# A change to a kernel

A Trainium2 kernel in raw Bass. Each change is traced through the code before it is run; then its result is given, and at the end why.

## The inputs

From the reference program:

~~~python
D_MODEL = 1024
BATCH = 1
SEQ = 512
DEPTH = 2
N_A_LAYERS = DEPTH // 2
N_B_LAYERS = DEPTH - N_A_LAYERS
D_FF = 4 * D_MODEL
NORM_EPS = 1e-6
NEG = -1e30
DIFF_HEAD_DIM = 64
DIFF_HEADS = D_MODEL // (2 * DIFF_HEAD_DIM)
Q_BLOCK = 128
REL_BUCKETS = 32
REL_MAX_DIST = 128
REL_HEADS = 2 * DIFF_HEADS
NSA_HEAD_DIM = 64
NSA_HEADS = D_MODEL // NSA_HEAD_DIM
NSA_KV_HEADS = 4
NSA_GROUP = NSA_HEADS // NSA_KV_HEADS
CMP_LEN = 32
CMP_STRIDE = 16
CMP_HIDDEN = 256
SLC_LEN = 64
SLC_TOPK = 16
SLC_FORCED_LOCAL = 2
FORCE_BONUS = 1e4
WINDOW = 512
NSA_Q_BLOCK = 32
NSA_IN_COLS = NSA_HEADS * NSA_HEAD_DIM + 3 * NSA_HEADS
KV_COLS = 6 * NSA_KV_HEADS * NSA_HEAD_DIM
N_A = DEPTH // 2
N_B = DEPTH - N_A
PLE_DIM = 256
EPS = 1e-6
ROPE_THETA = 10000.0
A_HEADS = 4
A_DQK = 128
A_DV = 256
A_QK = A_HEADS * A_DQK
A_VW = A_HEADS * A_DV
A_CONV = 4
A_CHUNK = 64
A_COLS = 2 * A_QK + 3 * A_VW + 2 * A_HEADS
B_KV_HEADS = 4
B_HD = 128
DILATED_GROUPS = ((128, 1), (512, 4), (2048, 16))
def setup_inputs(seed=0):
    out = dict(first_inputs(seed))
    for name, value in second_inputs(seed + 1).items():
        if name != "x":
            out[name + "_2"] = value
    return out
def setup_inputs(seed=0):
    import zlib
    import numpy as np
    out = dict(_drawn_inputs(seed))
    spreads = {}
    factors = {'attn_norm': 5.327,
     'mlp_norm': 2.79,
     'a_subln': 6.844,
     'kv_ada_b': 6.995,
     'kv_norm': 8.0,
     'cmp_pos': 4.37,
     'final_norm': 2.691,
     'norm_kv_2': 4.522,
     'knorm_2': 8.0,
     'norm_b_2': 4.578,
     'qnorm_b_2': 8.0,
     'ple_norm_2': 5.075}
    for name, (base, spread) in spreads.items():
        noise = np.random.default_rng([zlib.crc32(name.encode()), seed]).standard_normal(out[name].shape)
        drawn = base * np.exp(spread * noise) if base else spread * noise
        out[name] = __import__('jax').numpy.asarray(drawn.astype(out[name].dtype))
    for name, factor in factors.items():
        out[name] = (out[name] * factor).astype(out[name].dtype)
    return out
~~~

## The kernel

This version passes the check below. Parts that the changes do not touch are left out, as marked.

~~~python
import math
from contextlib import ExitStack
import numpy as np
import concourse.bass as bass
from concourse import mybir
F32 = mybir.dt.float32
F32R = mybir.dt.float32r
ALU = mybir.AluOpType
ACT = mybir.ActivationFunctionType
AX = mybir.AxisListType
P = 128
T = 512
D = 1024
KC = D // P
# ... lines 15 to 23 left out
SCALE = HD ** -0.5
# ... lines 25 to 32 left out
HALF0 = {}
_n = 0
for _name, _c in STREAM:
    HALF0[_name] = _n
# ... lines 37 to 43 left out
COL0 = {}
_n = 0
for _name, _c in COLS:
    COL0[_name] = _n
# ... lines 48 to 137 left out
def place(nc, ctx):
# ... lines 139 to 141 left out
    ctx.enter_context(nc.sbuf_tensor("arena", [P, size // 4], F32))
    K = 1024
    reg = {}
    at = 0
# ... lines 146 to 272 left out
def program(nc, d, out):
    ctx = ExitStack()
    with ctx:
        sb = place(nc, ctx)
        x, hH, hL, raw, wH, wL, tmp, rstd = (sb[n] for n in ("x", "hH", "hL", "raw", "wH", "wL", "tmp", "rstd"))
        cols, mods, ident, one = sb["cols"], sb["mods"], sb["ident"], sb["one"]
        bank = ctx.enter_context(nc.psum_tensor("bank", [P, 8, T], F32))
        fscr = nc.dram_tensor("bias_rows", (HEADS, 640), F32, kind="Internal").ap()
        sems = {}
        def sem(name):
            if name not in sems:
                sems[name] = ctx.enter_context(nc.semaphore(name))
            return sems[name]
        raw_in = [sem(f"raw_in{i}") for i in range(2)]
        w_hi, w_lo = sem("w_hi"), sem("w_lo")
        half_used = sem("half_used")
        acc_free = [sem(f"acc_free{i}") for i in range(2)]
        ada_in = [sem(f"ada_in{i}") for i in range(2)]
        ada_used = sem("ada_used")
        par_in, x_in = sem("par_in"), sem("x_in")
        sq_done, stat_mm, ln_done, rstd_done = sem("sq_done"), sem("stat_mm"), sem("ln_done"), sem("rstd_done")
        tmp_done, hf_done, h_hi, h_lo = sem("tmp_done"), sem("hf_done"), sem("h_hi"), sem("h_lo")
        ready = sem("ready")
        silu_e, cb_ready = sem("silu_e"), sem("cb_ready")
        mod_ready = sem("mod_ready")
# ... lines 298 to 301 left out
        def col(name, c=0):
            return cols[:, COL0[name] + c:COL0[name] + c + 1]
        def mod(c):
            return mods[:, c:c + 1]
        def hi(act, n):
            act.wait_ge(raw_in[n % 2], 16 * (n // 2 + 1))
            if n >= 2:
                act.wait_ge(half_used, n - 1)
            act.activation(wH[:, n % 2, :], raw[:, n % 2, :], ACT.Copy).then_inc(w_hi, 1)
        def lo(dve, n):
            dve.wait_ge(w_hi, n + 1)
            dve.tensor_tensor(wL[:, n % 2, :], raw[:, n % 2, :], wH[:, n % 2, :].bitcast(F32),
                              ALU.subtract).then_inc(w_lo, 1)
        def acc_wait(pe, a):
            if a >= 2:
                pe.wait_ge(acc_free[a % 2], 4 * (a // 2))
        def evac(eng, a, m):
            return bank[:, 4 * (a % 2) + m, :], acc_free[a % 2]
        def three(pe, o, l, r, start, stop):
            pe.matmul(o, l[0], r[0], start=start, stop=False)
            pe.matmul(o, l[0], r[1], start=False, stop=False)
            return pe.matmul(o, l[1], r[0], start=False, stop=stop)
# ... lines 324 to 378 stand in the diff
            for c in range(KC):
                if c + 2 < KC:
                    if c >= 1:
# ... lines 382 to 398 stand in the diff
        def xw_evac(a0):
            def w(eng, c):
# ... lines 401 to 409 stand in the diff
                dve.scalar_tensor_tensor(out=x[:, c0 + m, :], in0=o, scalar=gate(c0 + m), in1=x[:, c0 + m, :],
                                         op0=ALU.mult, op1=ALU.add).then_inc(freed, 1)
        def ada_sum(dve, slot, dst):
            return dve.tensor_tensor_reduce(slot, slot, sb["cb"][:, :], 1.0, 0.0, ALU.mult, ALU.add, dst)
        def ada_dve(dve, k, dst=None):
            j = k - ADA_FIRST
            dve.wait_ge(ada_in[j % 2], 16 * (j // 2 + 1))
            ada_sum(dve, sb["adab"][:, j % 2, :], mod(k) if dst is None else dst).then_inc(ada_used, 1)
# ... lines 418 to 428 left out
        block = ctx.enter_context(nc.Block())
        A_TILE = {"a_in": 0, "a_out": 6, "mlp0": 8, "kv": 24, "b_in": 27, "b_out": 29, "mlp1": 31, "m_in": 47,
# ... lines 431 to 544 left out
        def diff_act(act):
# ... lines 546 to 575 left out
            def tail(i, r):
                act.wait_ge(y_t, 2 * i + r + 1)
                act.activation(hH[:, 4 * r:4 * r + 4, i * P:(i + 1) * P],
                               bank[:, 7, :].rearrange("p (h q) -> p h q", h=4), ACT.Copy,
                               scale=one[:, 3:4]).then_inc(y_hi, 1)
# ... lines 581 to 594 left out
        hid_hi, hid_sq, hid_lo = sem("hid_hi"), sem("hid_sq"), sem("hid_lo")
        aH, aL, relu = sb["aH"], sb["aL"], sb["relu"]
        mst = sem("mst")
        def mlp_pe(pe, layer, hbase):
            n0, a0, b0 = HALF0[f"mlp{layer}"], A_TILE[f"mlp{layer}"], 4 * KC * layer
# ... lines 600 to 609 stand in the diff
                                pe.wait_ge(h_lo, hbase - KC + k + 1)
# ... lines 611 to 631 stand in the diff
                        act.wait_ge(hid_lo, g * 8 + (b0 + 4))
                    for m in range(4):
                        act.activation(relu[:, m, :], bank[:, 4 * st + m, :], ACT.Relu).then_inc(acc_free[st], 1)
# ... lines 635 to 672 stand in the diff
                for nn in range(8):
                    n = n0 + nn + 2
                    sp.wait_ge(w_lo, g * 8 + (n - 1))
                    sp.dma_start(raw[:, n % 2, :], d["wts"][bass.ds(g * 8 + n, 1)].rearrange("o p n -> (o p) n"))\
                        .then_inc(raw_in[n % 2], 16)
                    if layer == 0:
                        for r in range(2):
                            c = 2 * nn + r
                            sp.wait_ge(ada_used, g * 16 + (32 + c - 1))
# ... lines 682 to 687 stand in the diff
            dve.wait_ge(mod_ready, step + 1)
        def mod_scale(dve, c0, gain):
            g = COL0[gain[0]] + gain[1]
            dve.scalar_tensor_tensor(out=mods[:, c0:c0 + KC], in0=mods[:, c0:c0 + KC], scalar=1.0,
                                     in1=cols[:, g:g + KC], op0=ALU.add, op1=ALU.mult).then_inc(mod_ready, 1)
# ... lines 693 to 729 left out
        def act_first(act):
            for name, dst in (("cols", cols[:, :]), ("ident", ident[:, :]), ("oh", sb["oh"][:, :]),
# ... lines 732 to 734 left out
                else:
# ... lines 736 to 742 stand in the diff
                act.activation(sb["frow"][:, r * T:r * T + w], bank[0:HEADS, 6 + r, 0:w], ACT.Copy,
                               scale=1.0 / SCALE).then_inc(f_row, 1)
            act.wait_ge(lam_s, 2)
            act.activation(cc[:, 0, 2:4], cc[:, 0, 0:2], ACT.Exp).then_inc(lam_e, 1)
# ... lines 747 to 753 stand in the diff
                hi(act, 2 * a + 2)
                hi(act, 2 * a + 3)
                act.wait_ge(half_used, 2 * a + 2)
# ... lines 757 to 761 left out
                if a == 3:
                    for h in range(HEADS):
                        act.wait_ge(bt_mm, h + 1)
                        act.activation(sb["bt"][:, h, :], bank[:, h % 4, :], ACT.Copy).then_inc(bt_out, 1)
# ... lines 766 to 778 stand in the diff
                dve.memset(dst, value).then_inc(ready, 1)
            dve.memset(sb["mstage"][:, :], 0.0).then_inc(mst, 1)
            dve.wait_ge(silu_e, 1)
            ce, cb = sb["ce"][:, :], sb["cb"][:, :]
            dve.tensor_scalar(ce, ce, 1.0, None, ALU.add).then_inc(cb_ready, 1)
            dve.wait_ge(cb_ready, 1)
            dve.reciprocal(ce, ce).then_inc(cb_ready, 1)
# ... lines 786 to 791 stand in the diff
                    for r in range(2):
                        l = sb["lamb"]
                        dve.tensor_tensor_reduce(l[:, 2 * r, :], l[:, 2 * r, :], l[:, 2 * r + 1, :], 1.0, 0.0,
                                                 ALU.mult, ALU.add, cc[:, 0, r:r + 1]).then_inc(lam_s, 1)
# ... lines 796 to 802 left out
                for k in range(4):
                    ada_sum(dve, sb[f"ada{g // 2}"][:, 4 * (g % 2) + k, :], mod(4 * g + k)).then_inc(ada_pre, 1)
            lo(dve, 1)
# ... lines 806 to 812 stand in the diff
                ada_dve(dve, 17 + 2 * n)
            diff_dve(dve)
            dve.wait_ge(ada_used, 24)
# ... lines 816 to 832 stand in the diff
            pe.wait_ge(par_in, 96)
            pe.matmul(bank[0:HEADS, 6, :], sb["rb"][:, :], sb["oh"][:, 0:T], start=True, stop=True).then_inc(f_mm, 1)
            pe.matmul(bank[0:HEADS, 7, 0:P], sb["rb"][:, :], sb["oh"][:, T:640], start=True, stop=True).then_inc(f_mm, 1)
            for a in range(6):
# ... lines 837 to 845 left out
                tile_mm(pe, a, 2 * a, tok=a >= 4, hbase=0 if a == 0 else None)
# ... lines 847 to 854 stand in the diff
# ... lines 855 to 857 left out
        kv2, kd, vB, gx, gt, gate = (sb[n] for n in ("kv2", "kd", "vB", "gx", "gt", "gate"))
# ... lines 859 to 938 left out
        SCORED = [sum(len(x[3]) for x in UNITS[:u + 1]) for u in range(UN)]
# ... lines 940 to 1174 left out
        def sp_second(sp):
            for n in range(N_KV + 2, HALF0["mlp1"] + 2):
# ... lines 1177 to 1179 left out
                        sp.dma_start(sb[name].ap(), d[name]).then_inc(par3_in, 16)
# ... lines 1181 to 1189 stand in the diff
                hi(act, n + 3)
                act.wait_ge(half_used, n + 2)
                if a < 26:
                    spread(act, a, kv2 if a == 24 else kd, 1 if a == 24 else 0)
                else:
# ... lines 1195 to 1201 stand in the diff
            hi(act, N_C1)
            hi(act, N_C1 + 1)
# ... lines 1204 to 1220 left out
            act.activation(sB[0:48, 0, :], bank[0:48, 6, :], ACT.Copy).then_inc(g_e, 1)
            act.wait_ge(g_mm, 2)
            act.activation(gate[:, :, :, :].rearrange("p t h b -> p t (h b)"),
# ... lines 1224 to 1243 stand in the diff
            dve.wait_ge(par2_in, 64)
            for j in range(2):
                dve.wait_ge(ada_in[j], 16 * (ADA_ALL - ADA_FIRST) // 2)
            dve.wait_ge(acc_free[0], 4 * 13)
# ... lines 1248 to 1254 stand in the diff
            flat_dve(dve, 1)
            gelu_dve(dve, 0)
            lo(dve, N_C1)
# ... lines 1258 to 1279 left out
            dve.tensor_scalar(gate[:, :, :, :], gate[:, :, :, :], 1.0, None, ALU.add).then_inc(g_ready, 1)
            dve.wait_ge(g_ready, 1)
# ... lines 1282 to 1299 stand in the diff
            for a in (24, 25, 26):
                tile_mm(pe, a, N_KV + 2 * (a - 24), tok=a == 26, hbase=16 if a == 24 else None)
# ... lines 1302 to 1318 left out
            pe.wait_ge(acc_free[0], 4 * 15)
# ... lines 1320 to 1327 stand in the diff
        gm_hi, gm_lo, gg_mm = sem("gm_hi"), sem("gm_lo"), sem("gg_mm")
# ... lines 1329 to 1549 left out
        p_in, p_hi, p_lo, ple_x = (sem(n) for n in (
# ... lines 1551 to 1567 left out
        def ple_dve(dve, l, a, n):
# ... lines 1569 to 1579 left out
            for t in range(2):
# ... lines 1581 to 1584 left out
                for m in range(4):
# ... lines 1586 to 1591 stand in the diff
            pe.wait_ge(p_lo, l + 1)
            pe.wait_ge(w_lo, n + 5)
# ... lines 1594 to 1601 left out
        def sp_third(sp):
            for n in range(N_MI + 2, HALF0["kv2"] + 2):
                if n == N_MO + 2:
                    sp.wait_ge(y_lo, 16 + 8)
                    sp.dma_start(pF[:, :, :], d["p"][0]).then_inc(p_in, 16)
# ... lines 1607 to 1617 stand in the diff
                hi(act, n + 2)
                hi(act, n + 3)
                act.wait_ge(half_used, n + 2)
# ... lines 1621 to 1623 left out
                for m in range(4):
# ... lines 1625 to 1635 left out
                    else:
# ... lines 1637 to 1640 left out
                        act.activation(tmp[:, q % 3, :], o, ACT.Sigmoid).then_inc(zz_e, 1)
                if a == 54:
# ... lines 1643 to 1660 stand in the diff
            for a in range(47, 55):
                n = N_MI + 2 * (a - 47)
                lo(dve, n + 2)
# ... lines 1664 to 1674 left out
                for m in range(4):
# ... lines 1676 to 1678 left out
                    dve.tensor_tensor(zM[:, m, w], o, tmp[:, q % 3, :], ALU.mult).then_inc(freed, 1)
# ... lines 1680 to 1692 stand in the diff
            tile_mm(pe, 47, N_MI, hbase=40)
            for a in range(48, 55):
# ... lines 1695 to 1697 left out
                tile_mm(pe, a, N_MI + 2 * (a - 47), tok=a >= 49)
            pe.wait_ge(acc_free[0], 4 * 28)
            m_rows_pe(pe)
# ... lines 1701 to 1708 stand in the diff
            "rp", "hn_cp", "hn_sq", "hn_mm", "hn_ex", "hn_y"))
# ... lines 1710 to 1944 left out
        def act_fourth(act):
            def split2(a, n):
# ... lines 1947 to 1954 stand in the diff
            head_stat(act, 0)
# ... lines 1956 to 1962 stand in the diff
# ... lines 1963 to 1976 left out
# ... lines 1977 to 1984 stand in the diff
            for tab, g in (("rpK", "knorm"), ("rpQ", "qnorm")):
# ... lines 1986 to 1999 stand in the diff
                if t >= 2:
                    head_dve(dve, t - 1)
            lo(dve, N_DI + 8)
# ... lines 2003 to 2009 left out
# ... lines 2010 to 2019 stand in the diff
            tile_mm(pe, 61, N_K2, hbase=56)
            tile_mm(pe, 62, N_K2 + 2, tok=True)
# ... lines 2022 to 2031 left out
            for a in (67, 68):
# ... lines 2033 to 2045 stand in the diff
# ... lines 2046 to 2048 left out
            sp_fourth(sp)
# ... lines 2050 to 2061 stand in the diff
            dve_fourth(dve)
        @block.tensor
# ... lines 2064 to 2079 left out
~~~

## The check

Each version is built for the chip and then run in the instruction-level simulator with its race detector on. The run must end, and the outputs must be finite and agree with the reference within bounds. A version can fail by a data race, a semaphore race, a deadlock, NaN or inf, wrong values, a read of memory that it has not written, or a refusal by the build. The simulator fills memory that was never written with NaN and refuses most reads of bytes that still belong to an earlier tile. The race detector takes semaphore waits and drains, with what follows from them, as order. Queue order serves between TensorE's matmuls and transposes, except in the row-tile case below; on another engine it does not order a compute instruction's write after an earlier compute instruction's read, whatever the distance. It also counts as data races, when nothing orders them, two engines on one PSUM bank and 32-partition quadrant, reads included; two matmuls from different row tiles of one tiling mode into one bank and quadrant; and two Pool instructions in which different Q7 cores both read or both write the same 16 partitions, the cores being counted from each operand's start partition. A wait on an engine's compute instruction covers its earlier compute instructions. Most reads of SBUF or PSUM bytes last written under another tensor's name are refused, padding included.

## Change 1, to the kernel above

~~~diff
--- before.py
+++ after.py
@@ -324,55 +324,82 @@
         def wpart(s, k, c0, n, width=512):
             a = k * width + c0
             return wH[:, s, a:a + n], wL[:, s, a:a + n]
-        def tile_mm(pe, a, n0, xs=None, tok=False, hbase=None, between=None):
-            xh, xl = xs or (hH, hL)
+        def tile_mm(pe, a, n0, tok=False, hbase=None):
+            def block(j, kk, m):
+                s, k = (n0 + j) % 2, 4 * j + kk
+                if tok:
+                    l = (hH[:, k, m * P:(m + 1) * P], hL[:, k, m * P:(m + 1) * P])
+                    r = wpart(s, kk, 0, 512)
+                else:
+                    l, r = wpart(s, kk, m * P, P), (hH[:, k, :], hL[:, k, :])
+                return three(pe, bank[:, 4 * (a % 2) + m, :], l, r, k == 0, k == KC - 1)
             acc_wait(pe, a)
             for j in range(2):
                 pe.wait_ge(w_lo, n0 + j + 1)
-                s = (n0 + j) % 2
+                if j == 1 and a in DONE0:
+                    for m in range(4):
+                        for kk in range(4):
+                            last = block(j, kk, m)
+                        if m < 3:
+                            last.then_inc(m_done, 1)
+                    last.then_inc(half_used, 1)
+                    continue
                 for kk in range(4):
-                    k = 4 * j + kk
                     if hbase is not None:
-                        pe.wait_ge(h_lo, hbase + k + 1)
+                        pe.wait_ge(h_lo, hbase + 4 * j + kk + 1)
                     for m in range(4):
-                        o = bank[:, 4 * (a % 2) + m, :]
-                        if tok:
-                            l = (xh[:, k, m * P:(m + 1) * P], xl[:, k, m * P:(m + 1) * P])
-                            r = wpart(s, kk, 0, 512)
-                        else:
-                            l, r = wpart(s, kk, m * P, P), (xh[:, k, :], xl[:, k, :])
-                        last = three(pe, o, l, r, k == 0, k == KC - 1)
+                        last = block(j, kk, m)
                 last.then_inc(half_used, 1)
-                if j == 0 and between:
-                    between()
-        def stats_act(act, s, xwait, next_a, chunks=range(KC)):
+        DONE0 = {7: 0, 30: 15, 56: 30, 68: 33}
+        MLP_DONE0 = (3, 18)
+        m_done = sem("m_done")
+        def bank_done(eng, d0, m, used):
+            if m < 3:
+                eng.wait_ge(m_done, d0 + m + 1)
+            else:
+                eng.wait_ge(half_used, used)
+        sq_sum = sem("sq_sum")
+        def sq_slot(c):
+            return tmp[:, 0 if c == 0 else 1 + c % 2, :]
+        def sq_act(act, s, xwait, chunks):
             for c in chunks:
-                q = KC * s + c
                 xwait(act, c)
                 if c >= 3:
-                    act.wait_ge(stat_mm, q - 2)
-                act.activation(tmp[:, c % 3, :], x[:, c, :], ACT.Square).then_inc(sq_done, 1)
-            if c < KC - 1:
-                return
-            act.wait_ge(stat_mm, KC * s + KC)
+                    act.wait_ge(sq_sum, 6 * s + c - 2)
+                act.activation(sq_slot(c), x[:, c, :], ACT.Square).then_inc(sq_done, 1)
+        def sq_dve(dve, s, chunks):
+            for c in chunks:
+                dve.wait_ge(sq_done, KC * s + c + 1)
+                if c >= 2:
+                    dve.wait_ge(sq_sum, 6 * s + c - 1)
+                dve.tensor_tensor(sq_slot(0), sq_slot(0), sq_slot(c), ALU.add).then_inc(sq_sum, 1)
+        def stats_pe(pe, s, next_a):
+            acc_wait(pe, next_a)
+            if s == 0:
+                pe.wait_ge(ready, 4)
+            o = bank[:, 4 * (next_a % 2), :]
+            pe.wait_ge(sq_sum, 6 * s + 6)
+            pe.matmul(o, sb["mean"][:, :], sq_slot(0), start=True, stop=False)
+            pe.wait_ge(sq_done, KC * s + KC)
+            pe.matmul(o, sb["mean"][:, :], sq_slot(KC - 1), start=False, stop=True).then_inc(stat_mm, 1)
+        def rstd_act(act, s, next_a):
+            act.wait_ge(stat_mm, s + 1)
             act.activation(rstd[:, :], bank[:, 4 * (next_a % 2), :], ACT.Ln, bias=one[:, 1:2]).then_inc(ln_done, 1)
             act.wait_ge(ln_done, s + 1)
             act.activation(rstd[:, :], rstd[:, :], ACT.Exp, scale=-0.5).then_inc(rstd_done, 1)
-        def stats_pe(pe, s, next_a, chunks=range(KC)):
-            acc_wait(pe, next_a)
-            if s == 0:
-                pe.wait_ge(ready, 4)
-            for c in chunks:
-                pe.wait_ge(sq_done, KC * s + c + 1)
-                pe.matmul(bank[:, 4 * (next_a % 2), :], sb["mean"][:, :], tmp[:, c % 3, :],
-                          start=(c == 0), stop=(c == KC - 1)).then_inc(stat_mm, 1)
-        def apply_dve(dve, p, s):
+        def apply_dve(dve, p, s, scale, shift, mid=None):
             def product(c):
-                dve.tensor_tensor(tmp[:, c % 3, :], x[:, c, :], rstd[:, :], ALU.mult).then_inc(tmp_done, 1)
+                dve.scalar_tensor_tensor(out=tmp[:, c % 3, :], in0=x[:, c, :], scalar=scale(c), in1=rstd[:, :],
+                                         op0=ALU.mult, op1=ALU.mult).then_inc(tmp_done, 1)
             def rest(c):
                 dve.wait_ge(h_hi, KC * p + c + 1)
-                dve.tensor_tensor(hL[:, c, :], tmp[:, c % 3, :], hH[:, c, :].bitcast(F32),
-                                  ALU.subtract).then_inc(h_lo, 1)
+                if shift is None:
+                    dve.tensor_tensor(hL[:, c, :], tmp[:, c % 3, :], hH[:, c, :].bitcast(F32),
+                                      ALU.subtract).then_inc(h_lo, 1)
+                else:
+                    dve.scalar_tensor_tensor(out=hL[:, c, :], in0=tmp[:, c % 3, :], scalar=shift(c),
+                                             in1=hH[:, c, :].bitcast(F32), op0=ALU.add,
+                                             op1=ALU.subtract).then_inc(h_lo, 1)
             dve.wait_ge(rstd_done, s + 1)
             product(0)
             product(1)
@@ -382,17 +409,17 @@
                         dve.wait_ge(h_lo, KC * p + c)
                     product(c + 2)
                 rest(c)
-        def apply_act(act, p, scale, shift, free=None):
+                if c == 4 and mid:
+                    mid(dve)
+        def apply_act(act, p, shift, mid=None):
             for c in range(KC):
-                q = KC * p + c
-                act.wait_ge(tmp_done, q + 1)
-                b = shift(c) if shift else 0.0
-                act.activation(tmp[:, c % 3, :], tmp[:, c % 3, :], ACT.Identity, bias=b,
-                               scale=scale(c)).then_inc(hf_done, 1)
-                act.wait_ge(hf_done, q + 1)
-                if c == 0 and free:
-                    free(act)
-                act.activation(hH[:, c, :], tmp[:, c % 3, :], ACT.Copy).then_inc(h_hi, 1)
+                act.wait_ge(tmp_done, KC * p + c + 1)
+                if shift is None:
+                    act.activation(hH[:, c, :], tmp[:, c % 3, :], ACT.Copy).then_inc(h_hi, 1)
+                else:
+                    act.activation(hH[:, c, :], tmp[:, c % 3, :], ACT.Identity, bias=shift(c)).then_inc(h_hi, 1)
+                if c == 3 and mid:
+                    mid(act)
         EARLY, LATE = range(4), range(4, KC)
         def xw_loaded(eng, c):
             eng.wait_ge(x_in, 16)
@@ -401,9 +428,11 @@
                 a = a0 + c // 4
                 eng.wait_ge(acc_free[a % 2], 4 * (a // 2) + c % 4 + 1)
             return w
-        def residual_dve(dve, a, c0, gate):
+        def residual_dve(dve, a, c0, gate, each=None):
             for m in range(4):
                 o, freed = evac(dve, a, m)
+                if each:
+                    each(m)
                 if gate is None:
                     dve.tensor_tensor(x[:, c0 + m, :], o, x[:, c0 + m, :], ALU.add).then_inc(freed, 1)
                     continue
@@ -600,10 +629,22 @@
             with pe.Fori(0, 4) as g:
                 for q in range(4):
                     st = (a0 + q) % 2
+                    xs = (hH, hL) if q < 2 else (aH, aL)
+                    def block(j, kk, m):
+                        k = 4 * j + kk
+                        return three(pe, bank[:, 4 * st + m, :], wpart((n0 + j) % 2, kk, m * P, P),
+                                     (xs[0][:, k, :], xs[1][:, k, :]), k == 0, k == KC - 1)
                     pe.wait_ge(acc_free[st], g * 8 + 4 * ((a0 + q) // 2))
                     for j in range(2):
-                        nn = 2 * q + j
-                        pe.wait_ge(w_lo, g * 8 + (n0 + nn + 1))
+                        pe.wait_ge(w_lo, g * 8 + (n0 + 2 * q + j + 1))
+                        if q == 3 and j == 1:
+                            for m in range(4):
+                                for kk in range(4):
+                                    last = block(j, kk, m)
+                                if m < 3:
+                                    last.then_inc(m_done, 1)
+                            last.then_inc(half_used, 1)
+                            continue
                         for kk in range(4):
                             k = 4 * j + kk
                             if q == 0:
@@ -611,21 +652,30 @@
                             if q == 2:
                                 pe.wait_ge(hid_lo, g * 8 + (b0 + k + 1))
                             for m in range(4):
-                                xs = (hH, hL) if q < 2 else (aH, aL)
-                                last = three(pe, bank[:, 4 * st + m, :], wpart((n0 + nn) % 2, kk, m * P, P),
-                                             (xs[0][:, k, :], xs[1][:, k, :]), k == 0, k == KC - 1)
+                                last = block(j, kk, m)
                         last.then_inc(half_used, 1)
-        def mlp_act(act, layer):
+        def mlp_act(act, layer, s, next_a, finish):
             n0, a0, b0 = HALF0[f"mlp{layer}"], A_TILE[f"mlp{layer}"], 4 * KC * layer
-            with act.Fori(0, 4) as g:
+            def hi_ahead(g, n):
+                act.wait_ge(raw_in[n % 2], g * 64 + 16 * (n // 2 + 1))
+                act.wait_ge(half_used, g * 8 + (n - 1))
+                act.activation(wH[:, n % 2, :], raw[:, n % 2, :], ACT.Copy).then_inc(w_hi, 1)
+            def quarters(g, last):
                 for q in range(4):
-                    for j in range(2):
-                        n = n0 + 2 * q + j + 2
-                        act.wait_ge(raw_in[n % 2], g * 64 + 16 * (n // 2 + 1))
-                        act.wait_ge(half_used, g * 8 + (n - 1))
-                        act.activation(wH[:, n % 2, :], raw[:, n % 2, :], ACT.Copy).then_inc(w_hi, 1)
+                    if last and q == 3:
+                        sq_act(act, s, xw_evac(a0 + 14), EARLY)
+                        hi_ahead(g, n0 + 8)
+                        sq_act(act, s, xw_evac(a0 + 14), LATE)
+                        rstd_act(act, s, next_a)
+                        finish(lambda e: hi_ahead(g, n0 + 9))
+                        return
+                    hi_ahead(g, n0 + 2 * q + 2)
+                    hi_ahead(g, n0 + 2 * q + 3)
                     if q >= 2:
                         continue
+                    squares(g, q)
+            def squares(g, q):
+                if True:
                     st = (a0 + q) % 2
                     act.wait_ge(half_used, g * 8 + (n0 + 2 * q + 2))
                     if q == 1:
@@ -635,38 +685,74 @@
                     for m in range(4):
                         act.wait_ge(acc_free[st], g * 8 + (4 * ((a0 + q) // 2) + m + 1))
                         act.activation(aH[:, 4 * q + m, :], relu[:, m, :], ACT.Square).then_inc(hid_hi, 1)
-        def mlp_dve(dve, layer):
+            with act.Fori(0, 3) as g:
+                quarters(g, False)
+            quarters(3, True)
+        def mlp_dve(dve, layer, s, finish):
             n0, a0, b0 = HALF0[f"mlp{layer}"], A_TILE[f"mlp{layer}"], 4 * KC * layer
-            with dve.Fori(0, 4) as g:
-                def lo_ahead(n):
-                    dve.wait_ge(w_hi, g * 8 + (n + 1))
-                    dve.tensor_tensor(wL[:, n % 2, :], raw[:, n % 2, :], wH[:, n % 2, :].bitcast(F32),
-                                      ALU.subtract).then_inc(w_lo, 1)
+            def lo_ahead(g, n):
+                dve.wait_ge(w_hi, g * 8 + (n + 1))
+                dve.tensor_tensor(wL[:, n % 2, :], raw[:, n % 2, :], wH[:, n % 2, :].bitcast(F32),
+                                  ALU.subtract).then_inc(w_lo, 1)
+            def ada_sums(g, q):
+                for c in range(4 * q, 4 * q + 4):
+                    dve.wait_ge(ada_in[c % 2], g * 128 + 16 * ((32 + c) // 2 + 1))
+                    if c == 0:
+                        dve.wait_ge(mst, g + 1)
+                    ada_sum(dve, sb["adab"][:, c % 2, :], sb["mstage"][:, c:c + 1]).then_inc(ada_used, 1)
+            def ada_close(g, at):
+                dve.wait_ge(ada_used, g * 16 + 48)
+                dve.tensor_tensor(mods[:, at(48)], sb["mstage"][:, :], cols[:, at(COL0["ada_b"] + 48)],
+                                  ALU.add).then_inc(mst, 1)
+            def hidden(g, q):
+                for m in range(4):
+                    dve.wait_ge(hid_hi, g * 8 + (b0 + 4 * q + m + 1))
+                    dve.tensor_tensor(relu[:, m, :], relu[:, m, :], relu[:, m, :], ALU.mult).then_inc(hid_sq, 1)
+                for m in range(4):
+                    dve.wait_ge(hid_sq, g * 8 + (b0 + 4 * q + m + 1))
+                    dve.tensor_tensor(aL[:, 4 * q + m, :], relu[:, m, :], aH[:, 4 * q + m, :].bitcast(F32),
+                                      ALU.subtract).then_inc(hid_lo, 1)
+            def gate(c):
+                return mod(48 * layer + 40 + c)
+            def done(g, m):
+                if m < 3:
+                    dve.wait_ge(m_done, g * 3 + (MLP_DONE0[layer] + m + 1))
+                else:
+                    dve.wait_ge(half_used, g * 8 + (n0 + 8))
+            def quarters(g, last):
                 for q in range(4):
-                    lo_ahead(n0 + 2 * q + 2)
+                    if last and q == 3:
+                        if layer == 0:
+                            ada_sums(g, 3)
+                            ada_close(g, lambda b: slice(g * 16 + b, g * 16 + b + 16))
+                        lo_ahead(g, n0 + 8)
+                        def each(m):
+                            if m >= 2:
+                                sq_dve(dve, s, [m + 2])
+                            if m == 3:
+                                sq_dve(dve, s, [6])
+                            done(g, m)
+                        residual_dve(dve, a0 + 3, 4, gate, each)
+                        finish(lambda e: lo_ahead(g, n0 + 9))
+                        return
+                    lo_ahead(g, n0 + 2 * q + 2)
                     if layer == 0:
-                        for c in range(4 * q, 4 * q + 4):
-                            dve.wait_ge(ada_in[c % 2], g * 128 + 16 * ((32 + c) // 2 + 1))
-                            if c == 0:
-                                dve.wait_ge(mst, g + 1)
-                            ada_sum(dve, sb["adab"][:, c % 2, :], sb["mstage"][:, c:c + 1]).then_inc(ada_used, 1)
+                        ada_sums(g, q)
                     if q < 2:
-                        lo_ahead(n0 + 2 * q + 3)
-                        for m in range(4):
-                            dve.wait_ge(hid_hi, g * 8 + (b0 + 4 * q + m + 1))
-                            dve.tensor_tensor(relu[:, m, :], relu[:, m, :], relu[:, m, :], ALU.mult).then_inc(hid_sq, 1)
-                        for m in range(4):
-                            dve.wait_ge(hid_sq, g * 8 + (b0 + 4 * q + m + 1))
-                            dve.tensor_tensor(aL[:, 4 * q + m, :], relu[:, m, :], aH[:, 4 * q + m, :].bitcast(F32),
-                                              ALU.subtract).then_inc(hid_lo, 1)
+                        lo_ahead(g, n0 + 2 * q + 3)
+                        hidden(g, q)
                     else:
-                        dve.wait_ge(half_used, g * 8 + (n0 + 2 * q + 2))
-                        residual_dve(dve, a0 + q, 4 * (q - 2), lambda c: mod(48 * layer + 40 + c))
-                        lo_ahead(n0 + 2 * q + 3)
+                        if q == 2:
+                            dve.wait_ge(half_used, g * 8 + (n0 + 2 * q + 2))
+                        residual_dve(dve, a0 + q, 4 * (q - 2), gate, (lambda m: done(g, m)) if q == 3 else None)
+                        lo_ahead(g, n0 + 2 * q + 3)
+                        if last:
+                            sq_dve(dve, s, [1, 2, 3])
                 if layer == 0:
-                    dve.wait_ge(ada_used, g * 16 + 48)
-                    dve.tensor_tensor(mods[:, bass.ds(g * 16 + 48, 16)], sb["mstage"][:, :],
-                                      cols[:, bass.ds(g * 16 + (COL0["ada_b"] + 48), 16)], ALU.add).then_inc(mst, 1)
+                    ada_close(g, lambda b: bass.ds(g * 16 + b, 16))
+            with dve.Fori(0, 3) as g:
+                quarters(g, False)
+            quarters(3, True)
         def mlp_sp(sp, layer):
             n0 = HALF0[f"mlp{layer}"]
             with sp.Fori(0, 4) as g:
@@ -682,6 +768,14 @@
                             sp.dma_start(sb["adab"][:, c % 2, :],
                                          d["ada"][bass.ds(g * 16 + (48 + c), 1)].rearrange("o p n -> (o p) n"))\
                                 .then_inc(ada_in[c % 2], 16)
+        def second_tile(dve, s, a, gate, used):
+            def each(m):
+                if m >= 2:
+                    sq_dve(dve, s, [m + 2])
+                if m == 3:
+                    sq_dve(dve, s, [6])
+                bank_done(dve, DONE0[a], m, used)
+            residual_dve(dve, a, 4, gate, each)
         def mod_cols(dve, c0, n, step):
             dve.tensor_tensor(mods[:, c0:c0 + n], mods[:, c0:c0 + n], cols[:, COL0["ada_b"] + c0:COL0["ada_b"] + c0 + n],
                               ALU.add).then_inc(mod_ready, 1)
@@ -736,7 +830,8 @@
                     act.dma_start(dst, d[name]).then_inc(par_in, 16)
             act.wait_ge(cb_back, 16)
             act.activation(sb["ce"][:, :], sb["cb"][:, :], ACT.Exp, scale=-1.0).then_inc(silu_e, 1)
-            stats_act(act, 0, xw_loaded, 0)
+            sq_act(act, 0, xw_loaded, range(KC))
+            rstd_act(act, 0, 0)
             for r in range(2):
                 act.wait_ge(f_mm, r + 1)
                 w = (T, P)[r]
@@ -747,7 +842,7 @@
             hi(act, 0)
             hi(act, 1)
             act.wait_ge(mod_ready, 2)
-            apply_act(act, 0, lambda c: mod(8 + c), lambda c: mod(c))
+            apply_act(act, 0, lambda c: mod(c))
             act.wait_ge(f_out, 16)
             act.wait_ge(lam_ready, 2)
             for a in range(6):
@@ -766,13 +861,16 @@
             diff_act(act)
             hi(act, 14)
             hi(act, 15)
-            stats_act(act, 1, xw_evac(6), 8, EARLY)
+            sq_act(act, 1, xw_evac(6), EARLY)
             hi(act, 16)
-            hi(act, 17)
-            stats_act(act, 1, xw_evac(6), 8, LATE)
+            sq_act(act, 1, xw_evac(6), LATE)
+            rstd_act(act, 1, 8)
             act.wait_ge(mod_ready, 5)
-            apply_act(act, 1, lambda c: mod(32 + c), lambda c: mod(24 + c))
-            mlp_act(act, 0)
+            apply_act(act, 1, lambda c: mod(24 + c), lambda e: hi(e, 17))
+            def finish(mid):
+                act.wait_ge(mod_ready, 8)
+                apply_act(act, 2, lambda c: mod(96 + c), mid)
+            mlp_act(act, 0, 2, 24, finish)
         def dve_first(dve):
             for dst, value in ((sb["mean"][:, :], 1.0 / D), (one[:, 1:2], EPS), (sb["rb"][32:33, :], NEG),
                                (one[:, 0:1], 0.0)):
@@ -786,6 +884,7 @@
             dve.wait_ge(cb_ready, 2)
             dve.tensor_tensor(cb, cb, ce, ALU.mult).then_inc(cb_ready, 1)
             dve.wait_ge(cb_ready, 3)
+            sq_dve(dve, 0, range(1, 7))
             for g in range(4):
                 if g == 3:
                     dve.wait_ge(par_in, 96)
@@ -806,7 +905,8 @@
             dve.wait_ge(ada_pre, 16)
             mod_cols(dve, 0, 16, 0)
             mod_scale(dve, 8, ("attn_norm", 0))
-            apply_dve(dve, 0, 0)
+            dve.wait_ge(mod_ready, 2)
+            apply_dve(dve, 0, 0, lambda c: mod(8 + c), lambda c: mod(c))
             for n in range(12):
                 lo(dve, n + 2)
                 ada_dve(dve, 16 + 2 * n)
@@ -816,17 +916,29 @@
             mod_cols(dve, 16, 24, 2)
             mod_scale(dve, 32, ("mlp_norm", 0))
             dve.wait_ge(cb_back, 32)
-            for a in (6, 7):
-                lo(dve, 2 * a + 2)
-                for k in range(4):
-                    ada_dve(dve, 40 + 4 * (a - 6) + k)
-                dve.wait_ge(half_used, 2 * a + 2)
-                residual_dve(dve, a, 4 * (a - 6), lambda c: mod(16 + c))
-                lo(dve, 2 * a + 3)
+            lo(dve, 14)
+            for k in range(4):
+                ada_dve(dve, 40 + k)
+            dve.wait_ge(half_used, 14)
+            residual_dve(dve, 6, 0, lambda c: mod(16 + c))
+            lo(dve, 15)
+            sq_dve(dve, 1, [1, 2, 3])
+            for k in range(4, 8):
+                ada_dve(dve, 40 + k)
             dve.wait_ge(ada_used, 32)
             mod_cols(dve, 40, 8, 4)
-            apply_dve(dve, 1, 1)
-            mlp_dve(dve, 0)
+            lo(dve, 16)
+            second_tile(dve, 1, 7, lambda c: mod(16 + c), 16)
+            dve.wait_ge(mod_ready, 5)
+            apply_dve(dve, 1, 1, lambda c: mod(32 + c), lambda c: mod(24 + c), lambda e: lo(e, 17))
+            def finish(mid):
+                dve.wait_ge(mst, 5)
+                mod_scale(dve, 104, ("kv_norm", 0))
+                mod_scale(dve, 56, ("attn_norm", 8))
+                mod_scale(dve, 80, ("mlp_norm", 8))
+                dve.wait_ge(mod_ready, 8)
+                apply_dve(dve, 2, 2, lambda c: mod(104 + c), lambda c: mod(96 + c), mid)
+            mlp_dve(dve, 0, 2, finish)
         def pe_first(pe):
             stats_pe(pe, 0, 0)
             pe.wait_ge(ready, 4)
@@ -847,8 +959,8 @@
             diff_pe(pe)
             pe.wait_ge(y_lo, 8)
             tile_mm(pe, 6, 12)
-            tile_mm(pe, 7, 14, between=lambda: stats_pe(pe, 1, 8, EARLY))
-            stats_pe(pe, 1, 8, LATE)
+            tile_mm(pe, 7, 14)
+            stats_pe(pe, 1, 8)
             mlp_pe(pe, 0, 16)
         N_KV, N_C0, N_B0, N_C1, N_B1 = (HALF0[n] for n in ("kv", "cmp0", "b_in0", "cmp1", "b_in1"))
         kv_ev, f_ff, f_lo = sem("kv_ev"), sem("f_ff"), sem("f_lo")
@@ -1181,9 +1293,6 @@
                 load_half(sp, n)
             mlp_sp(sp, 1)
         def act_second(act):
-            stats_act(act, 2, xw_evac(22), 24)
-            act.wait_ge(mod_ready, 8)
-            apply_act(act, 2, lambda c: mod(104 + c), lambda c: mod(96 + c))
             for a in (24, 25, 26):
                 n = N_KV + 2 * (a - 24)
                 hi(act, n + 2)
@@ -1195,7 +1304,7 @@
                     for m in range(4):
                         o, freed = evac(act, a, m)
                         act.activation(vB[:, m, :], o, ACT.Copy).then_inc(freed, 1)
-            apply_act(act, 3, lambda c: mod(56 + c), lambda c: mod(48 + c))
+            apply_act(act, 3, lambda c: mod(48 + c))
             hi(act, N_B0)
             hi(act, N_B0 + 1)
             gelu_act(act, 0, N_B0)
@@ -1224,20 +1333,16 @@
                            bank[:, 7, 0:NT * 48].rearrange("p (t n) -> p t n", t=NT), ACT.Exp, scale=-1.0)\
                 .then_inc(g_e, 1)
             nsa_act(act)
-            for a in (29, 30):
-                n = HALF0["b_out"] + 2 * (a - 29)
-                hi(act, n + 2)
-                hi(act, n + 3)
-                stats_act(act, 3, xw_evac(29), 31, EARLY if a == 29 else LATE)
-            apply_act(act, 4, lambda c: mod(80 + c), lambda c: mod(72 + c))
-            mlp_act(act, 1)
-            stats_act(act, 4, xw_evac(45), 47)
+            n = HALF0["b_out"]
+            hi(act, n + 2)
+            hi(act, n + 3)
+            sq_act(act, 3, xw_evac(29), EARLY)
+            hi(act, n + 4)
+            sq_act(act, 3, xw_evac(29), LATE)
+            rstd_act(act, 3, 31)
+            apply_act(act, 4, lambda c: mod(72 + c), lambda e: hi(e, n + 5))
+            mlp_act(act, 1, 4, 47, norms_act_third)
         def dve_second(dve):
-            dve.wait_ge(mst, 5)
-            mod_scale(dve, 104, ("kv_norm", 0))
-            mod_scale(dve, 56, ("attn_norm", 8))
-            mod_scale(dve, 80, ("mlp_norm", 8))
-            apply_dve(dve, 2, 2)
             for n in range(N_KV + 2, N_KV + 6):
                 lo(dve, n)
             dve.memset(gx[:, :, :, :], 0.0).then_inc(vb_set, 1)
@@ -1248,7 +1353,7 @@
             flat_dve(dve, 0)
             lo(dve, N_KV + 6)
             lo(dve, N_KV + 7)
-            apply_dve(dve, 3, 2)
+            apply_dve(dve, 3, 2, lambda c: mod(56 + c), lambda c: mod(48 + c))
             lo(dve, N_B0)
             lo(dve, N_B0 + 1)
             dve.wait_ge(half_used, N_B0)
@@ -1282,18 +1387,16 @@
             dve.reciprocal(gate[:, :, :, :], gate[:, :, :, :]).then_inc(g_ready, 1)
             dve.wait_ge(g_ready, 2)
             nsa_dve(dve)
-            for a in (29, 30):
-                n = HALF0["b_out"] + 2 * (a - 29)
-                lo(dve, n + 2)
-                dve.wait_ge(half_used, n + 2)
-                residual_dve(dve, a, 4 * (a - 29), lambda c: mod(64 + c))
-                lo(dve, n + 3)
-            apply_dve(dve, 4, 3)
-            mlp_dve(dve, 1)
-            dve.wait_ge(rstd_done, 5)
-            for c in range(KC):
-                dve.scalar_tensor_tensor(out=x[:, c, :], in0=x[:, c, :], scalar=col("final_norm", c), in1=rstd[:, :],
-                                         op0=ALU.mult, op1=ALU.mult).then_inc(f_norm, 1)
+            n = HALF0["b_out"]
+            lo(dve, n + 2)
+            dve.wait_ge(half_used, n + 2)
+            residual_dve(dve, 29, 0, lambda c: mod(64 + c))
+            lo(dve, n + 3)
+            sq_dve(dve, 3, [1, 2, 3])
+            lo(dve, n + 4)
+            second_tile(dve, 3, 30, lambda c: mod(64 + c), n + 4)
+            apply_dve(dve, 4, 3, lambda c: mod(80 + c), lambda c: mod(72 + c), lambda e: lo(e, n + 5))
+            mlp_dve(dve, 1, 4, norms_dve_third)
         f_norm, par3_in = sem("f_norm"), sem("par3_in")
         def pe_second(pe):
             stats_pe(pe, 2, 24)
@@ -1320,8 +1423,8 @@
             nsa_pe(pe)
             pe.wait_ge(y_lo, 8 + 8)
             tile_mm(pe, 29, HALF0["b_out"])
-            tile_mm(pe, 30, HALF0["b_out"] + 2, between=lambda: stats_pe(pe, 3, 31, EARLY))
-            stats_pe(pe, 3, 31, LATE)
+            tile_mm(pe, 30, HALF0["b_out"] + 2)
+            stats_pe(pe, 3, 31)
             mlp_pe(pe, 1, 40)
             stats_pe(pe, 4, 47)
         N_MI, N_MO, N_G0, N_P0 = (HALF0[n] for n in ("m_in", "m_out", "ple0g", "ple0p"))
@@ -1586,6 +1689,8 @@
                     c = 4 * t + m
                     dve.wait_ge(acc_free[(a + 2 + t) % 2], 4 * ((a + 2 + t) // 2) + m + 1)
                     dve.tensor_tensor(x[:, c, :], x[:, c, :], sg[:, c, :], ALU.add).then_inc(ple_x, 1)
+                if l == 0:
+                    sq_dve(dve, 7, ([1, 2], [3, 4, 5, 6])[t])
         def ple_pe(pe, l, a, n, hbase):
             tile_mm(pe, a, n, hbase=hbase)
             tile_mm(pe, a + 1, n + 2)
@@ -1607,11 +1712,23 @@
                     for name in ("rope", "dmask"):
                         sp.dma_start(sb[name].ap(), d[name]).then_inc(par3_in, 16)
                 load_half(sp, n)
+        def norms_act_third(mid):
+            sq_act(act_eng[0], 5, lambda e, c: e.wait_ge(f_norm, c + 1), range(KC))
+            rstd_act(act_eng[0], 5, 47)
+            apply_act(act_eng[0], 5, None, mid)
+        def norms_dve_third(mid):
+            dve = dve_eng[0]
+            dve.wait_ge(rstd_done, 5)
+            for c in range(KC):
+                dve.scalar_tensor_tensor(out=x[:, c, :], in0=x[:, c, :], scalar=col("final_norm", c), in1=rstd[:, :],
+                                         op0=ALU.mult, op1=ALU.mult).then_inc(f_norm, 1)
+                if c >= 2:
+                    sq_dve(dve, 5, [c - 1])
+            dve.wait_ge(f_norm, KC)
+            apply_dve(dve, 5, 5, lambda c: col("norm_a", c), None, mid)
         def act_third(act):
             act.wait_ge(par3_in, 32)
             act.activation(sb["gmH"][:, :, :], sb["gm"][:, :, :], ACT.Copy).then_inc(gm_hi, 1)
-            stats_act(act, 5, lambda e, c: e.wait_ge(f_norm, c + 1), 47)
-            apply_act(act, 5, lambda c: col("norm_a", c), None)
             act.preload_act_table_set("sigmoid_and_others")
             for a in range(47, 55):
                 n = N_MI + 2 * (a - 47)
@@ -1643,18 +1760,18 @@
                     act.preload_act_table_set(EXP_LN)
                     m_rows_act(act)
             m_core_act(act)
-            for a in (55, 56):
-                n = N_MO + 2 * (a - 55)
-                hi(act, n + 2)
-                hi(act, n + 3)
-                stats_act(act, 6, xw_evac(55), 57, EARLY if a == 55 else LATE)
-            apply_act(act, 6, lambda c: col("ple_norm", c), None)
+            hi(act, N_MO + 2)
+            hi(act, N_MO + 3)
+            sq_act(act, 6, xw_evac(55), EARLY)
+            hi(act, N_MO + 4)
+            sq_act(act, 6, xw_evac(55), LATE)
+            rstd_act(act, 6, 57)
+            apply_act(act, 6, None, lambda e: hi(e, N_MO + 5))
             ple_act(act, 0, 57, N_G0)
         def dve_third(dve):
             dve.wait_ge(gm_hi, 1)
             dve.tensor_tensor(sb["gmL"][:, :, :], sb["gm"][:, :, :], sb["gmH"][:, :, :].bitcast(F32),
                               ALU.subtract).then_inc(gm_lo, 1)
-            apply_dve(dve, 5, 5)
             dve.memset(sb["ones"][:, :], 1.0).then_inc(xc0, 1)
             dve.memset(vM[:, :, :, 256:257], 1.0).then_inc(xc0, 1)
             dve.wait_ge(xc0, 2)
@@ -1680,13 +1797,14 @@
             for a in (53, 54):
                 dve.wait_ge(acc_free[a % 2], 4 * (a // 2) + 4)
             m_core_dve(dve)
-            for a in (55, 56):
-                n = N_MO + 2 * (a - 55)
-                lo(dve, n + 2)
-                dve.wait_ge(half_used, n + 2)
-                residual_dve(dve, a, 4 * (a - 55), None)
-                lo(dve, n + 3)
-            apply_dve(dve, 6, 6)
+            lo(dve, N_MO + 2)
+            dve.wait_ge(half_used, N_MO + 2)
+            residual_dve(dve, 55, 0, None)
+            lo(dve, N_MO + 3)
+            sq_dve(dve, 6, [1, 2, 3])
+            lo(dve, N_MO + 4)
+            second_tile(dve, 6, 56, None, N_MO + 4)
+            apply_dve(dve, 6, 6, lambda c: col("ple_norm", c), None, lambda e: lo(e, N_MO + 5))
             ple_dve(dve, 0, 57, N_G0)
         def pe_third(pe):
             stats_pe(pe, 5, 47)
@@ -1701,8 +1819,8 @@
             m_core_pe(pe)
             pe.wait_ge(y_lo, 16 + 8)
             tile_mm(pe, 55, N_MO)
-            tile_mm(pe, 56, N_MO + 2, between=lambda: stats_pe(pe, 6, 57, EARLY))
-            stats_pe(pe, 6, 57, LATE)
+            tile_mm(pe, 56, N_MO + 2)
+            stats_pe(pe, 6, 57)
             ple_pe(pe, 0, 57, N_G0, 48)
         N_K2, N_DI, N_DO, N_G1 = (HALF0[n] for n in ("kv2", "d_in", "d_out", "ple1g"))
         rp, hn_cp, hn_sq, hn_mm, hn_ex, hn_y = (sem(n) for n in (
@@ -1947,8 +2065,9 @@
                 hi(act, n + 2)
                 hi(act, n + 3)
                 act.wait_ge(half_used, n + 2)
-            stats_act(act, 7, lambda e, c: e.wait_ge(ple_x, c + 1), 61)
-            apply_act(act, 7, lambda c: col("norm_kv", c), None)
+            sq_act(act, 7, lambda e, c: e.wait_ge(ple_x, c + 1), range(KC))
+            rstd_act(act, 7, 61)
+            apply_act(act, 7, None)
             split2(61, N_K2)
             head_copy(act, 0)
             split2(62, N_K2 + 2)
@@ -1956,7 +2075,7 @@
             for m in range(4):
                 o, freed = evac(act, 62, m)
                 act.activation(vD[:, m, :], o, ACT.Copy).then_inc(freed, 1)
-            apply_act(act, 8, lambda c: col("norm_b", c), None)
+            apply_act(act, 8, None)
             split2(63, N_DI)
             head_copy(act, 1)
             split2(64, N_DI + 2)
@@ -1977,8 +2096,9 @@
             d_act(act)
             hi(act, N_DO + 2)
             hi(act, N_DO + 3)
-            stats_act(act, 8, xw_evac(67), 69)
-            apply_act(act, 9, lambda c: col("ple_norm", 8 + c), None)
+            sq_act(act, 8, xw_evac(67), range(KC))
+            rstd_act(act, 8, 69)
+            apply_act(act, 9, None)
             ple_act(act, 1, 69, N_G1)
         def dve_fourth(dve):
             dve.wait_ge(par3_in, 64)
@@ -1986,14 +2106,14 @@
                 for j in range(2):
                     dve.tensor_scalar(sb[tab][:, j, :], sb["rope"][:, j, :], col(g + "_s" * j), None, ALU.mult)\
                         .then_inc(rp, 1)
-            apply_dve(dve, 7, 7)
+            apply_dve(dve, 7, 7, lambda c: col("norm_kv", c), None)
             dve.wait_ge(rp, 4)
             lo(dve, N_K2 + 2)
             lo(dve, N_K2 + 3)
             lo(dve, N_K2 + 4)
             lo(dve, N_K2 + 5)
             head_dve(dve, 0)
-            apply_dve(dve, 8, 7)
+            apply_dve(dve, 8, 7, lambda c: col("norm_b", c), None)
             for t in range(1, 4):
                 lo(dve, N_DI + 2 * t)
                 lo(dve, N_DI + 2 * t + 1)
@@ -2010,10 +2130,11 @@
             d_dve(dve)
             lo(dve, N_DO + 2)
             lo(dve, N_DO + 3)
-            for a in (67, 68):
-                dve.wait_ge(half_used, N_DO + a - 66)
-                residual_dve(dve, a, 4 * (a - 67), None)
-            apply_dve(dve, 9, 8)
+            dve.wait_ge(half_used, N_DO + 1)
+            residual_dve(dve, 67, 0, None)
+            sq_dve(dve, 8, [1, 2, 3])
+            second_tile(dve, 8, 68, None, N_DO + 2)
+            apply_dve(dve, 9, 8, lambda c: col("ple_norm", 8 + c), None)
             ple_dve(dve, 1, 69, N_G1)
         def pe_fourth(pe):
             stats_pe(pe, 7, 61)
@@ -2033,13 +2154,16 @@
                 n = N_DO + a - 67
                 acc_wait(pe, a)
                 pe.wait_ge(w_lo, n + 1)
-                for k in range(4):
-                    for m in range(4):
+                for m in range(4):
+                    for k in range(4):
                         last = three(pe, bank[:, 4 * (a % 2) + m, :], wpart(n % 2, k, m * P, P),
                                      (hH[:, k, :], hL[:, k, :]), k == 0, k == 3)
+                    if a == 68 and m < 3:
+                        last.then_inc(m_done, 1)
                 last.then_inc(half_used, 1)
             stats_pe(pe, 8, 69)
             ple_pe(pe, 1, 69, N_G1, 72)
+        act_eng, dve_eng = [], []
         @block.sync
         def _(sp):
             sp_first(sp)
@@ -2050,12 +2174,14 @@
         @block.scalar
         def _(act):
             act.preload_act_table_set(EXP_LN)
+            act_eng.append(act)
             act_first(act)
             act_second(act)
             act_third(act)
             act_fourth(act)
         @block.vector
         def _(dve):
+            dve_eng.append(dve)
             dve_first(dve)
             dve_second(dve)
             dve_third(dve)
~~~

### Trace

1. The hunks in order.
   - `tile_mm` loses `xs`/`between`. For tiles in `DONE0` it runs the second half bank by bank with a new `m_done`.
   - Square sums move to DVE (`sq_sum`, tmp slots 0 to 2), with two stat matmuls instead of eight. `stat_mm` counts one per norm.
   - `apply_dve` folds in the scale, and `apply_act` writes `hH` directly. Both take a `mid`.
   - `residual_dve` gains `each`.
   - The MLP loops on ACT and DVE become `Fori(0, 3)` plus an unrolled trip. PE keeps four trips and adds `m_done`.
   - Call sites: norms 2 and 5 move into the MLP tails, the tail `hi`/`lo` are split, norm 7's sums sit in `ple_dve`, and d_out runs bank-outer.

2. `m_done` totals. Each listed tile gives 3 and each MLP 4*3 = 12. Tile 7 covers 0 to 3, mlp0 3 to 15, tile 30 15 to 18, mlp1 18 to 30, tile 56 30 to 33, tile 68 33 to 36. `DONE0` and `MLP_DONE0 = (3, 18)` match. The fourth bank uses `half_used`: 16 for tile 7 (halves 14 and 15), `n + 4` for 30, `N_MO + 4` for 56, and `N_DO + 2` for 68, which has one half. In the loop `done` waits on `g * 3 + (MLP_DONE0[layer] + m + 1)`: 4, 5, 6 for g=0 and 13, 14, 15 for g=3.

3. Can DVE read a bank that PE still writes? Tile 7 uses banks 4 to 7. With m outer, bank 4 gets k = 4..7 and then `last.then_inc(m_done, 1)`, so PE is on bank 5 while DVE reads bank 4. The Trainium skill guards PSUM by bank and says matmuls complete in order. The start flag stays with k = 0. Disjoint banks close it.

4. Square slots: c=0 takes slot 0, odd c slot 2, even c slot 1.
   - ACT at c=3 waits `sq_sum` 6s+1, the add of c=1 from slot 2. At c=4 it waits 6s+2, and at c=7 6s+5, the add of c=5.
   - DVE at c=1 waits `sq_done` 8s+2, which covers slots 0 and 1 of the sequence. From c=2 it also waits its own earlier add.
   - PE waits `sq_sum` 6s+6 for slot 0 and `sq_done` 8s+8 for slot 2.
   Every reuse has a wait.

5. Could a new norm's first squares overwrite `tmp` while an old apply still reads it? For s=1, ACT first waits `acc_free` of tile 6, which DVE increments long after the `rest` calls, and each `rest` waited on ACT's `h_hi`. For s=5, `f_norm` follows `rstd_done` 5, and ACT itself waited `stat_mm` 5. Closed.

6. Apply. `product(c+2)` overwrites the slot of c-1 after `h_lo` for c, hence after `rest(c-1)`, which waited `h_hi`. The ACT in-place write is gone, so its `hf_done` wait is not needed. `hH` rounds tmp+shift and `hL` is (tmp+shift)-hH, the same split as before. DVE now reads the scales: p=0 waits `mod_ready` 2, p=1 waits 5, p=2 waits 8, and later ones follow those. `col("norm_a")` lies in `cols`, loaded under `par_in` 96, which DVE waited for.

7. Deadlock around tile 7. ACT runs hi(14), hi(15), EARLY, hi(16), LATE. DVE runs lo(14), residual 6, lo(15), sums 1 to 3, ada 44 to 47, lo(16), second tile. EARLY c=3 needs `sq_sum` 7, the add of c=1, which needs only c=0 and 1. hi(16) needs `half_used` 15, which comes from tile 7's first half after lo(14). In the second tile, the sum of c=4 at m=2 needs residual m=0. At m=3, c=5 needs m=1 and c=6 needs m=2, all issued earlier. c=7 follows m=3. PE then has all six adds.

8. Do ada 44 to 47, now ahead of lo(16), starve? The SP part is left out. The printed loops show that MLP loading begins at half `n0 + 2` = 18, so the load that would need lo(16) belongs to `mlp_sp`, whose own ada columns start at 48. No printed line makes them wait on lo(16).

9. `mid` for p=1: ACT after c=3 runs hi(17), waiting `half_used` 16, already true since `stat_mm` follows tile 7. DVE runs lo(17) after `rest(4)`, which needs ACT c=4 behind that hi. PE's half 16 needs chunks 0 to 3 only. No cycle.

10. Last MLP trip, layer 0, g=3. ACT at q=3 waits EARLY on tile 22: `acc_free[0]` from 45, and even tiles 0 to 20 give 44. DVE at q=2 finishes the residual, lo of local `n0+7`, then sums 1 to 3. It then runs ada 12 to 15 and the close before lo(`n0+8`). SP at nn=7 waits `w_lo` through half `n0+7`, done, and its ada columns wait on `ada_used` up to column 13. Neither needs lo(`n0+8`). `mst` reaches 1+4 = 5, and the static slice is mods 96..111, as `ds` gave for g=3. `hi_ahead(3, n0 + 9)` is half 49 with raw count 192+208 = 400, what hi(49) would wait. `act_second` then starts at N_KV+2, with no half twice or missing.

11. Stat banks. `stats_pe(2, 24)` writes bank 0 after `acc_free[0]` 48, tile 22's evacuation, while DVE drains tile 23 in banks 4 to 7. Norm 3 uses bank 4 while tile 30 sits in 0 to 3. Norm 8 uses bank 4 after tile 67.

12. Norm 5 in the tail: DVE's `f_norm` at c=2 is followed by the sum of c=1, needing squares 0 and 1, whose `f_norm` 2 is issued. The last is c=7 with sum 6. `f_norm` 8 is waited before the products, closing the read of `x`. ACT rewrites `rstd` only after square 7, which waited `f_norm` 8. `act_eng` and `dve_eng` are filled before the calls. gmH moving later keeps `par3_in` 32, which SP issues before `mlp_sp`.

13. Norm 7 in `ple_dve`: after t=0, sums 1 and 2 need squares 0 to 2, which need `ple_x` 3, already issued among four. `act_fourth` opens with `sq_act`, so ACT must only finish `ple_act`. Whether that part needs DVE's t=1 work is in left-out lines; the projection's printed wait `w_lo, n + 5` stands before both its tiles. t=1 then gives sums 3 to 6 after chunks 4 to 7.

14. Forecast: every followed wait has its producer ahead of it. The riskiest new access is DVE reading one bank of a tile still being computed, closed by `m_done` on the last matmul of that bank. Next is the sum inside `ple_dve`, which leans on unseen lines. Callers of removed parameters in those lines cannot be checked. A pass is expected.

Verdict before the run: it passes the check (chance of passing: 82 in 100).

### Result

The version passed the check. It also gave the right result on a Trainium2 chip.

## Why change 1 passed

A near version failed with a data race:

~~~text
RaceCondition: Single-core race (core 0)
READ(mods_58) without proper synchronization with prior op WRITE(mods_58) which is DVE instruction #57, but this READ is only synchronized with DVE instructions through #56.
Prior Instruction I-3488 : DVE TensorScalarPtr wait:S[mod_ready]>=1 out=[dt.float32@mods_58_set+8:[[112, 128], [1, 8]]] in=[dt.float32@mods_58_set+8:[[112, 128], [1, 8]], 1, dt.float32@cols_57_set:[[247, 128], [1, 8]]] op0=AluOpType.add reverse0=False op1=AluOpType.mult reverse1=False apply_transpose=False is_tensor_scalar_addr=False is_scalar_tensor_tensor=True is_tensor_tensor_scan=False negate_second_output=False  update:S[mod_ready]++1
[cut]
~~~

From that version to this one:

~~~diff
--- before.py
+++ after.py
@@ -906,4 +906,5 @@
             mod_cols(dve, 0, 16, 0)
             mod_scale(dve, 8, ("attn_norm", 0))
+            dve.wait_ge(mod_ready, 2)
             apply_dve(dve, 0, 0, lambda c: mod(8 + c), lambda c: mod(c))
             for n in range(12):
@@ -929,4 +930,5 @@
             lo(dve, 16)
             second_tile(dve, 1, 7, lambda c: mod(16 + c), 16)
+            dve.wait_ge(mod_ready, 5)
             apply_dve(dve, 1, 1, lambda c: mod(32 + c), lambda c: mod(24 + c), lambda e: lo(e, 17))
             def finish(mid):
~~~

The easiest place to break was the move of the norm's scale from ScalarE to VectorE. `apply_act` used to read `mod(8 + c)` after `act.wait_ge(mod_ready, 2)`. Now `product(c)` reads it as a scalar on the engine that wrote it: `mod_scale(dve, 8, ("attn_norm", 0))` writes mods 8 to 15 and raises `mod_ready` to 2. Before it, `mod_cols` waits only for `mod_ready` 1, and `rstd_done` comes from a ScalarE chain that has not yet waited for `mod_ready`. ScalarE's own wait for 2 comes later and does not hold `product(0)`.

The added `dve.wait_ge(mod_ready, 2)` before `apply_dve(dve, 0, 0, ...)` closes this. The near version lacks it. Its message names I-3488, whose output is eight columns at `mods_58_set+8` and whose wait is `mod_ready>=1`: this is that `mod_scale`, DVE #57. The read is covered only through #56, likely the `mod_cols` add. The reading instruction is cut; likely it is `product(0)`.

The rule is in the check, which takes semaphore waits and drains as order. The Trainium skill's VectorE page agrees: its pipeline flush does not make a same-engine read-after-write safe. The near version on a chip: not run.

The trace in hindsight. The forecast was right. Step 6 decided it: "p=0 waits `mod_ready` 2" is the wait whose absence raced in the near version, though the step did not say that only this wait orders the two VectorE instructions. Step 14 ranked the bank-by-bank PSUM read as riskiest; the passing run made that read under the race detector, but no run shown leaves out its `m_done` waits.

One detail is false. Step 4 says the wait on `sq_done` 8s+2 "covers slots 0 and 1 of the sequence"; squares 0 and 1 lie in tmp slots 0 and 2. The conclusion stands. The other counts check.

Steps 8 and 13 leaned on left-out SP and `ple_act` lines. The pass settles those doubts in the simulator, and the chip run gave the right result.

To carry over. When an operand's reader moves to the engine that writes it, check that this engine itself waits for the writer's semaphore count before the first read; on VectorE, program order does not make the read-after-write safe.
